# A change to a kernel

A Trainium2 kernel in Tile for eight cores. Each change is traced through the code before it is run; then its result is given, and at the end why.

## The inputs

From the reference program:

~~~python
D_MODEL = 1024
BATCH = 1
SEQ = 512
DEPTH = 1
GRID_W = 64
CTX_LEN = 256
RET_W = D_MODEL // 2
RET_HEADS = 4
RET_HEAD_DIM = RET_W // RET_HEADS
RET_CHUNK = 128
ROPE_BASE = 10000.0
ROPE_FREQS = RET_HEAD_DIM // 4
FNET_W = D_MODEL // 4
FNET_GROUPS = 4
FNET_GROUP_DIM = FNET_W // FNET_GROUPS
GMLP_W = D_MODEL // 4
GMLP_GROUPS = 4
GMLP_GROUP_DIM = GMLP_W // GMLP_GROUPS
GMLP_CHUNK = 128
N_BRANCH = 3
D_FF = 4 * D_MODEL
EPS = 1e-6
IN_W = 4 * RET_W + FNET_W + 2 * GMLP_W + N_BRANCH * D_MODEL
IN_SPLITS = (RET_W, 2 * RET_W, 3 * RET_W, 4 * RET_W, 4 * RET_W + FNET_W,
             4 * RET_W + FNET_W + GMLP_W, 4 * RET_W + FNET_W + 2 * GMLP_W)
kernel_name = "hybrid_retention_fourier_sgu_prefix_dit"
_first_inputs = setup_float32
_narrow_inputs = setup_float32
~~~

The reference program's inputs, by name, type and shape, before any split over the cores:

~~~text
x: bfloat16 [1, 512, 1024]
c: bfloat16 [1, 1024]
ctx: bfloat16 [1, 256, 1024]
c_ctx: bfloat16 [1024]
w_mod: bfloat16 [1, 1024, 6144]
b_mod: bfloat16 [1, 6144]
g_pre_mix: bfloat16 [1, 1024]
g_post_mix: bfloat16 [1, 1024]
g_pre_mlp: bfloat16 [1, 1024]
g_post_mlp: bfloat16 [1, 1024]
w_in: bfloat16 [1, 1024, 5888]
ret_decay_logit: bfloat16 [1, 2, 4]
sgu_w_s: bfloat16 [1, 4, 128, 128]
sgu_b_s: bfloat16 [1, 4, 128]
sgu_norm: bfloat16 [1, 256]
w_branch_a: bfloat16 [1, 512, 1024]
w_branch_b: bfloat16 [1, 256, 1024]
w_branch_c: bfloat16 [1, 256, 1024]
w_out: bfloat16 [1, 1024, 1024]
w_up: bfloat16 [1, 1024, 4096]
w_down: bfloat16 [1, 4096, 1024]
~~~

## The kernel

This version passes the check below.

~~~python
import numpy as np
import ml_dtypes
from concourse import mybir
import concourse.bass as bass
from concourse.masks import make_identity
BF = mybir.dt.bfloat16
F32 = mybir.dt.float32
ACT = mybir.ActivationFunctionType
ALU = mybir.AluOpType
AX = mybir.AxisListType
C8 = ("core_a", "core_b", "hbm")
GROUPS = [list(range(8))]
EPS = 1e-6
def input_shard_spec():
    ab = ("core_a", "core_b")
    return {
        "c": (None, C8),
        "c_ctx": (C8,),
        "w_mod": (None, C8, None),
        "ret_decay_logit": (None, None, ab),
        "sgu_w_s": (None, ab, None, None),
        "sgu_b_s": (None, ab, None),
        "sgu_norm": (None, ab),
        "w_branch_a": (None, None, C8),
        "w_branch_b": (None, None, C8),
        "w_branch_c": (None, None, C8),
        "w_out": (None, C8, None),
        "w_up": (None, None, C8),
        "w_down": (None, C8, None),
    }
def _tables():
    freqs = 10000.0 ** (-np.arange(32) / 32.0)
    shared = np.zeros((128, 400))
    fa = np.outer(freqs, np.arange(8))
    fb = np.outer(freqs, np.arange(64))
    for q in range(2):
        shared[64 * q:64 * q + 32, 0:8] = np.cos(fa)
        shared[64 * q:64 * q + 32, 8:16] = np.sin(fa)
        shared[64 * q + 32:64 * q + 64, 16:80] = np.cos(fb)
        shared[64 * q + 32:64 * q + 64, 80:144] = np.sin(fb)
    i = np.arange(64)
    shared[i + 64, 144 + i] = -1.0
    shared[i, 144 + i + 64] = 1.0
    jk = np.outer(i, i) * (2 * np.pi / 64)
    shared[0:64, 272:336] = np.cos(jk) / 8.0
    shared[0:64, 336:400] = -np.sin(jk) / 8.0
    per = np.zeros((2, 128, 778))
    p = np.arange(128)
    for half in range(2):
        for res in range(4):
            k = half * 256 + 4 * np.arange(64) + res
            th = (np.outer(p, k) % 512) * (2 * np.pi / 512)
            c, sn = np.cos(th) / np.sqrt(512.0), np.sin(th) / np.sqrt(512.0)
            per[half, :, res * 128:res * 128 + 128] = np.concatenate([c, sn], axis=1)
            if res == 1:
                per[half, :, 512:640] = np.concatenate([-sn, c], axis=1)
            if res == 3:
                per[half, :, 640:768] = np.concatenate([sn, -c], axis=1)
        per[half, :, 768:772] = shared[:, 4 * half:4 * half + 4]
        per[half, :, 772:776] = shared[:, 8 + 4 * half:12 + 4 * half]
        per[half, :, 776] = half * 256
    sel = np.zeros((8, 2, 128))
    for pp in range(2):
        for m in range(128):
            sel[2 * (m // 32) + pp, pp, m] = 1.0
    t = np.arange(512)
    ang = np.concatenate([np.outer(freqs, t // 64), np.outer(freqs, t % 64)], axis=0)
    ang = np.concatenate([ang, ang], axis=0)
    rope = np.concatenate([np.cos(ang), np.sin(ang)], axis=1).astype(ml_dtypes.bfloat16)
    return rope, shared[:, 144:400].astype(ml_dtypes.bfloat16), per.astype(ml_dtypes.bfloat16), sel.astype(ml_dtypes.bfloat16)
def kernel(tc, ins, outs):
    nc = tc.nc
    V, S, P, T, Y = nc.vector, nc.scalar, nc.gpsimd, nc.tensor, nc.sync
    rope_np, shared_np, per_np, sel_np = _tables()
    rope_d = nc.inline_tensor(rope_np, name="rope_tab")
    shared_d = nc.inline_tensor(shared_np, name="shared_tab")
    per_d = nc.inline_tensor(per_np, name="percore_tab")
    sel_d = nc.inline_tensor(sel_np, name="sel_tab")
    from contextlib import ExitStack
    with ExitStack() as es:
        pool = es.enter_context(tc.sbuf_pool(name="sb", bufs=1))
        psp = es.enter_context(tc.psum_pool(name="ps", bufs=8))
        es.enter_context(tc.manual_schedule())
        def sb(shape, dt, name, tag=None):
            return pool.tile(shape, dt, name=name, tag=tag or name)
        cnt = [0]
        def bank(shape=(128, 512), dt=F32):
            cnt[0] += 1
            return psp.tile(list(shape), dt, name=f"bk{cnt[0]}", tag="bk")
        def after(later, earlier, reason="pace"):
            tc.add_manual_dep(later.ins, earlier.ins.name,
                              mybir.DependencyInfo(mybir.DependencyClass.Sync, mybir.DependencyReason.DATA), reason=reason)
        R1 = sb([128, 8, 32], F32, "R1")
        R2 = sb([128, 8, 32], F32, "R2")
        G = sb([128, 8, 512], BF, "G")
        RY = [[sb([128, 8, 128], BF, f"RY{a}{i}") for i in range(2)] for a in range(2)]
        H = [[sb([128, 8, 128], BF, f"H{a}{i}") for i in range(2)] for a in range(2)]
        RV = [[sb([128, 8, 128], BF, f"RV{a}{i}") for i in range(2)] for a in range(2)]
        OG = [sb([128, 8, 256], BF, f"OG{i}") for i in range(2)]
        cc = es.enter_context(tc.collective(
            replica_groups=GROUPS, sems=17,
            shared_outs=[R1[:], R2[:], G[:]] + [t[:] for z in (RY, H, RV) for w in z for t in w] + [o[:] for o in OG]))
        sems = list(cc.sems)
        def gather(dst, src):
            s = sems.pop(0)
            inc = cc.remote_dma_broadcast_einops(dst, src, remote_sem=s, repeat="R p f -> S p R f")
            cc.wait_inc(s, inc, acquire=[dst])
        def a2a(dst, src):
            s = sems.pop(0)
            inc = cc.remote_dma_broadcast_einops(dst, src, remote_sem=s, rearrange="R p S f -> S p R f")
            cc.wait_inc(s, inc, acquire=[dst])
        cT = sb([128, 2], BF, "cT")
        xs = sb([128, 4, 1024], BF, "xs", "xs_h")
        cs = sb([128, 2, 1024], BF, "cs", "cs_h")
        wm = sb([128, 6144], BF, "wm", "wm_dd")
        wk = sb([128, 8, 128], BF, "wk")
        wv = sb([128, 8, 128], BF, "wv")
        wq = sb([128, 8, 128], BF, "wq")
        wg = sb([128, 8, 128], BF, "wg")
        wfuv = sb([128, 8, 3, 64], BF, "wfuv")
        wgt = [sb([128, 8, 128], BF, f"wgt{i}") for i in range(3)]
        per = sb([128, 778], BF, "per")
        sh = sb([128, 256], BF, "sh")
        rope = sb([128, 1024], BF, "rope")
        xo = sb([64, 1024], BF, "xo")
        wa = sb([128, 4, 128], BF, "wa")
        wbc = sb([128, 4, 128], BF, "wbc")
        wo = sb([128, 1024], BF, "wo")
        wup = sb([128, 8, 512], BF, "wup")
        wdn = sb([128, 4, 1024], BF, "wdn")
        xv = ins["x"][0].rearrange("(t p) d -> p t d", p=128)
        wupv = ins["w_up"][0].rearrange("(k p) n -> p k n", p=128)
        win = ins["w_in"][0].rearrange("(k p) n -> p k n", p=128)
        Y.dma_start(out=cT[:, 0:1], in_=ins["c"][0, :].rearrange("(p o) -> p o", o=1))
        S.dma_start(out=cT[:, 1:2], in_=ins["c_ctx"][:].rearrange("(p o) -> p o", o=1))
        wmd = S.dma_start(out=wm[:, 0:2048], in_=ins["w_mod"][0, :, 0:2048])
        S.preload_act_table_set("natural_log_exp_and_others")
        Y.dma_start(out=xs[:, 0, :], in_=xv[:, 0, :])
        for t in range(1, 4):
            Y.dma_start(out=xs[:, t, :], in_=xv[:, t, :])
        pid = Y.partition_id()
        hh = pid // 2
        half_ = pid % 2
        q_ = []
        def load(out, in_, win_=6, dep=None):
            d = Y.dma_start(out=out, in_=in_)
            if dep is not None:
                after(d, dep)
            elif len(q_) >= win_:
                after(d, q_[-win_])
            q_.append(d)
            return d
        base_b = sb([128, 1], BF, "base_b")
        Y.dma_start(out=base_b[:], in_=per_d[bass.ds(half_, 1), :, 776:777].rearrange("o p f -> p (o f)"))
        ident = sb([128, 128], BF, "ident")
        make_identity(nc, ident[:])
        vrow1 = sb([24, 128], BF, "vrow1")
        vrow2 = sb([56, 128], BF, "vrow2")
        bm = ins["b_mod"][0].rearrange("(j p) -> j p", p=128)
        P.dma_start(out=vrow1[0:16, :], in_=bm[0:16, :])
        P.dma_start(out=vrow1[16:24, :], in_=ins["g_pre_mix"][0].rearrange("(j p) -> j p", p=128))
        lgt = sb([128, 2], BF, "lgt")
        ws = sb([128, 128], BF, "ws")
        gnr = sb([128, 64], BF, "gnr")
        bsc = sb([128, 1], BF, "bsc")
        selt = sb([8, 2, 128], BF, "selt")
        def loads(first):
            load(wk[:], win[:, :, bass.ds(hh * 128 + 512, 128)], dep=first)
            load(wv[:], win[:, :, bass.ds(hh * 128 + 1024, 128)])
            load(cs[:], ins["ctx"][0].rearrange("(t p) d -> p t d", p=128))
            load(rope[:], rope_d[:])
            load(sh[:], shared_d[:])
            load(wq[:], win[:, :, bass.ds(hh * 128, 128)])
            for b_ in range(1, 4):
                load(wfuv[:, :, b_ % 3, :], win[:, :, bass.ds(hh * 64 + 2048 + 256 * (b_ % 3), 64)])
            load(wg[:], win[:, :, bass.ds(hh * 128 + 1536, 128)])
            load(ws[:], ins["sgu_w_s"][0, 0])
            load(gnr[:], ins["sgu_norm"][:].broadcast_to([128, 64]))
            load(bsc[:], ins["sgu_b_s"][0, 0].rearrange("(p o) -> p o", o=1))
            load(wgt[0][:], win[:, :, bass.ds(pid * 128 + 2816, 128)])
            for a in range(2):
                load(xo[32 * a:32 * a + 32], ins["x"][0, bass.ds(pid * 32 + 256 * a, 32), :])
            load(per[:], per_d[bass.ds(half_, 1)].rearrange("o p f -> p (o f)"))
            for i in range(1, 3):
                load(wgt[i][:], win[:, :, bass.ds(pid * 128 + 2816 + 1024 * i, 128)])
            load(wa[:], ins["w_branch_a"][0].rearrange("(k p) n -> p k n", p=128))
            load(wbc[0:64], ins["w_branch_b"][0].rearrange("(k p) n -> p k n", p=64))
            load(wbc[64:128], ins["w_branch_c"][0].rearrange("(k p) n -> p k n", p=64))
            load(selt[:], sel_d[:])
            load(vrow2[0:32, :], bm[16:48, :])
            for j, nm in enumerate(["g_post_mix", "g_pre_mlp", "g_post_mlp"]):
                load(vrow2[32 + 8 * j:40 + 8 * j, :], ins[nm][0].rearrange("(j p) -> j p", p=128))
            load(wo[:], ins["w_out"][0])
            load(wup[:, 0:4], wupv[:, 0:4])
        P.dma_start(out=lgt[:], in_=ins["ret_decay_logit"][0].rearrange("a b -> b a").broadcast_to([128, 2]))
        iot = sb([128, 640], F32, "iot", "iot_a")
        P.iota(iot[:], pattern=[[1, 640]], base=-384, channel_multiplier=-1, allow_small_or_imprecise_dtypes=True)
        wu = sb([128, 512], BF, "wu")
        V.memset(wu[:], 0.0)
        epst = sb([128, 1], F32, "epst")
        V.memset(epst[:], EPS)
        one_d = sb([128, 128], BF, "one_d")
        V.memset(one_d[:], 1.0 / 1024.0)
        one_h = sb([128, 128], BF, "one_h")
        V.memset(one_h[:], 1.0 / 128.0)
        ones = sb([128, 64], BF, "ones")
        V.memset(ones[:], 1.0)
        def rsq(out, in_, bias=None):
            if bias is None:
                S.activation(out=out, in_=in_, func=ACT.Ln)
            else:
                S.activation(out=out, in_=in_, func=ACT.Ln, bias=bias)
            S.activation(out=out, in_=out, func=ACT.Exp, scale=-0.5)
        WB = [bank()]
        def warm(n, w=512):
            for _ in range(n):
                T.matmul(WB[0][:, 0:w], lhsT=wu[:, 0:128], rhs=wu[:, 0:w], start=True, stop=True)
        vpid = V.partition_id()
        vhalf = vpid % 2
        ce = sb([128, 2], F32, "ce")
        cb = sb([128, 2], BF, "cb")
        s1 = sb([128, 32], F32, "s1")
        sA = sb([128, 6], F32, "sA")
        sB = sb([128, 6], F32, "sB")
        rr = sb([128, 6], F32, "rr")
        junk = sb([128, 512], BF, "junk")
        junk2 = sb([128, 512], BF, "junk2")
        xb = [None] * 4
        def src(t):
            return xs[:, t, :] if t < 4 else cs[:, t - 4, :]
        def squares(t):
            S.activation(out=junk[:], in_=src(t)[:, 0:512], func=ACT.Square, scale=1.0 / 32.0, accum_out=sA[:, t:t + 1])
            V.scalar_tensor_tensor(out=junk2[:], in0=src(t)[:, 512:1024], scalar=1.0 / 1024.0, in1=src(t)[:, 512:1024],
                                   op0=ALU.mult, op1=ALU.mult, accum_out=sB[:, t:t + 1])
        def rnorm(t):
            c = slice(t, t + 1)
            V.scalar_tensor_tensor(out=sA[:, c], in0=sA[:, c], scalar=EPS, in1=sB[:, c], op0=ALU.add, op1=ALU.add)
            S.activation(out=rr[:, c], in_=sA[:, c], func=ACT.Ln)
            S.activation(out=rr[:, c], in_=rr[:, c], func=ACT.Exp, scale=-0.5)
        dgr = sb([128, 2, 128], BF, "dgr")
        def dscale(t):
            V.tensor_scalar(out=dgr[:, t - 4, :], in0=ident[:], scalar1=rr[:, t:t + 1], scalar2=None, op0=ALU.mult)
        def scale_t(t, a, eng=1):
            d = src(t)[:, a * 512:a * 512 + 512]
            if eng:
                return V.tensor_scalar(out=d, in0=d, scalar1=rr[:, t:t + 1], scalar2=None, op0=ALU.mult)
            return S.activation(out=d, in_=d, func=ACT.Copy, scale=rr[:, t:t + 1])
        def trans(t):
            for k in range(8):
                T.transpose(xb[k // 2][:, k % 2, t * 128:t * 128 + 128], src(t)[:, k * 128:k * 128 + 128], ident[:])
        def stat(t0, t1):
            V.scalar_tensor_tensor(out=sA[:, t0:t1], in0=sA[:, t0:t1], scalar=EPS, in1=sB[:, t0:t1], op0=ALU.add, op1=ALU.add)
        warm(11)
        S.activation(out=ce[:], in_=cT[:], func=ACT.Exp, scale=-1.0)
        V.tensor_scalar(out=ce[:], in0=ce[:], scalar1=1.0, scalar2=None, op0=ALU.add)
        V.reciprocal(out=ce[:], in_=ce[:])
        V.tensor_tensor(out=cb[:], in0=cT[:], in1=ce[:], op=ALU.mult)
        squares(0)
        pv = bank([128, 64])
        pm = pv[:, 0:32].rearrange("p (a b) -> p a b", b=2)
        for j in range(16):
            T.matmul(pm[:, j, :], lhsT=wm[:, j * 128:j * 128 + 128], rhs=cb[:], start=True, stop=True)
        stat(0, 1)
        rsq(rr[:, 0:1], sA[:, 0:1])
        scale_t(0, 0)
        loads(scale_t(0, 1))
        S.copy(out=s1[:], in_=pv[:, 0:32])
        gather(R1[:], s1[:])
        for i in range(4):
            xb[i] = bank([128, 2, 512], BF)
        trans(0)
        squares(1)
        squares(2)
        stat(1, 3)
        rsq(rr[:, 1:3], sA[:, 1:3])
        squares(3)
        warm(7)
        T.matmul(pv[:, 32:56], lhsT=vrow1[:], rhs=ident[0:24, 0:24], start=True, stop=True)
        vT = sb([128, 80], F32, "vT")
        S.copy(out=vT[:, 0:24], in_=pv[:, 32:56])
        scale_t(1, 0)
        scale_t(1, 1)
        warm(2)
        trans(1)
        stat(3, 4)
        rsq(rr[:, 3:4], sA[:, 3:4])
        scale_t(2, 0)
        scale_t(2, 1)
        trans(2)
        scale_t(3, 0)
        scale_t(3, 1, 0)
        warm(1)
        trans(3)
        lx = sb([128, 2], F32, "lx")
        la = sb([128, 2], F32, "la")
        lg = sb([128, 2], F32, "lg")
        basef = sb([128, 1], F32, "basef")
        P.tensor_copy(out=basef[:], in_=base_b[:])
        P.tensor_scalar(out=lg[:], in0=lgt[:], scalar1=0.0, scalar2=None, op0=ALU.min)
        P.tensor_scalar(out=lx[:], in0=lg[:], scalar1=2.0, scalar2=None, op0=ALU.mult)
        P.tensor_tensor(out=lx[:], in0=lx[:], in1=lgt[:], op=ALU.subtract)
        m4 = sb([128, 4, 32], F32, "m4")
        m1 = sb([128, 32], F32, "m1")
        P.tensor_tensor(out=m4[:], in0=R1[:, 0:4, :], in1=R1[:, 4:8, :], op=ALU.add)
        P.tensor_tensor(out=m4[:, 0:2], in0=m4[:, 0:2], in1=m4[:, 2:4], op=ALU.add)
        P.tensor_tensor(out=m1[:], in0=m4[:, 0], in1=m4[:, 1], op=ALU.add)
        m1v = m1[:].rearrange("p (a b) -> p a b", b=2)
        P.tensor_tensor(out=m1v, in0=m1v, in1=vT[:, 0:16].unsqueeze(2).broadcast_to([128, 16, 2]), op=ALU.add)
        P.tensor_scalar(out=m1v[:, 8:16, :], in0=m1v[:, 8:16, :], scalar1=1.0, scalar2=None, op0=ALU.add)
        P.tensor_tensor(out=m1v[:, 8:16, :], in0=m1v[:, 8:16, :], in1=vT[:, 16:24].unsqueeze(2).broadcast_to([128, 8, 2]), op=ALU.mult)
        hT = sb([128, 8, 512], BF, "hT")
        hcT = sb([128, 8, 256], BF, "hcT")
        hq = sb([128, 8, 256], BF, "hq")
        nlg = sb([128, 1], F32, "nlg")
        bf_ = sb([128, 1], F32, "bf_")
        bb_ = sb([128, 1], F32, "bb_")
        c2 = sb([128, 1], F32, "c2")
        c3 = sb([128, 1], F32, "c3")
        S.activation(out=la[:], in_=lx[:], func=ACT.Exp)
        S.activation(out=la[:], in_=la[:], func=ACT.Ln, bias=1.0)
        P.tensor_tensor(out=lg[:], in0=lg[:], in1=la[:], op=ALU.subtract)
        P.tensor_scalar(out=nlg[:], in0=lg[:, 1:2], scalar1=-1.0, scalar2=None, op0=ALU.mult)
        P.tensor_scalar(out=bf_[:], in0=basef[:], scalar1=256.0, scalar2=lg[:, 0:1], op0=ALU.add, op1=ALU.mult)
        P.tensor_scalar(out=bb_[:], in0=basef[:], scalar1=-512.0, scalar2=nlg[:], op0=ALU.add, op1=ALU.mult)
        P.tensor_tensor(out=c2[:], in0=basef[:], in1=nlg[:], op=ALU.mult)
        P.tensor_scalar(out=c3[:], in0=basef[:], scalar1=lg[:, 0:1], scalar2=c2[:], op0=ALU.mult, op1=ALU.subtract)
        ms1 = sb([128, 640], F32, "ms1", "z0")
        P.tensor_scalar(out=ms1[:], in0=iot[:], scalar1=lg[:, 0:1], scalar2=c3[:], op0=ALU.mult, op1=ALU.add)
        def modul(dst, srcp, k, b, eng):
            if eng:
                V.tensor_scalar(out=dst, in0=srcp, scalar1=m1v[:, 8 + k, b:b + 1], scalar2=m1v[:, k, b:b + 1], op0=ALU.mult, op1=ALU.add)
            else:
                S.activation(out=dst, in_=srcp, func=ACT.Identity, scale=m1v[:, 8 + k, b:b + 1], bias=m1v[:, k, b:b + 1])
        KO = (0, 2, 1, 3, 6, 7, 4, 5)
        KC = (0, 4, 1, 5, 2, 6, 3, 7)
        for k, e in ((2, 1), (0, 0), (3, 1), (1, 0), (6, 1), (4, 0), (7, 1), (5, 1)):
            modul(hT[:, k, :], xb[k // 2][:, k % 2, :], k, 0, e)
        KT = bank()
        VB = bank([128, 4, 128])
        for k in KO:
            T.matmul(KT[:], lhsT=wk[:, k, :], rhs=hT[:, k, :], start=(k == 0), stop=(k == 5))
        for k in range(8):
            for t in range(4):
                T.matmul(VB[:, t, :], lhsT=hT[:, k, t * 128:t * 128 + 128], rhs=wv[:, k, :],
                         start=(k == 0 and t == 0), stop=(k == 7), skip_group_check=True)
        M = sb([128, 640], BF, "M")
        MC = sb([128, 384], BF, "MC")
        E1 = sb([128, 384], BF, "E1")
        E2 = sb([128, 384], BF, "E2")
        DK = 128.0 ** -0.5
        V.tensor_copy(out=hq[:], in_=hT[:, :, bass.ds(vhalf * 256, 256)])
        S.activation(out=E1[:], in_=iot[:, 256:640], func=ACT.Exp, scale=lg[:, 0:1], bias=bf_[:])
        squares(4)
        ks = sb([128, 512], BF, "ks")
        S.activation(out=ks[:], in_=KT[:], func=ACT.Copy, scale=DK)
        squares(5)
        kr = sb([128, 512], BF, "kr")
        kt = sb([128, 512], BF, "kt")
        cosf = rope[:, 0:512]
        sinf = rope[:, 512:1024]
        P.tensor_tensor(out=kr[:], in0=ks[:], in1=cosf, op=ALU.mult)
        rot = sh[:, 0:128]
        RK = bank()
        T.matmul(RK[:], lhsT=rot, rhs=ks[:], start=True, stop=True)
        ms2 = sb([128, 640], F32, "ms2", "z1")
        V.scalar_tensor_tensor(out=ms2[:], in0=iot[:], scalar=nlg[:], in1=ms1[:], op0=ALU.mult, op1=ALU.min)
        V.scalar_tensor_tensor(out=sA[:, 4:6], in0=sA[:, 4:6], scalar=EPS, in1=sB[:, 4:6], op0=ALU.add, op1=ALU.add)
        rsq(rr[:, 4:6], sA[:, 4:6])
        S.activation(out=M[:], in_=ms2[:], func=ACT.Exp, bias=c2[:])
        S.activation(out=E2[:], in_=iot[:, 256:640], func=ACT.Exp, scale=nlg[:], bias=bb_[:])
        dscale(4)
        dscale(5)
        V.tensor_tensor(out=kt[:], in0=RK[:], in1=sinf, op=ALU.mult)
        P.tensor_tensor(out=MC[:], in0=E1[:], in1=E2[:], op=ALU.add)
        P.tensor_tensor(out=kr[:], in0=kr[:], in1=kt[:], op=ALU.add)
        QB = bank([128, 256])
        for k in range(8):
            T.matmul(QB[:], lhsT=wq[:, k, :], rhs=hq[:, k, :], start=(k == 0), stop=(k == 7))
        cbk = [bank([128, 2, 256]) for _ in range(4)]
        for t in range(2):
            for k in KC:
                T.matmul(cbk[k // 2][:, k % 2, t * 128:t * 128 + 128], lhsT=src(4 + t)[:, k * 128:k * 128 + 128],
                         rhs=dgr[:, t, :], start=True, stop=True)
        qs = sb([128, 256], BF, "qs")
        S.copy(out=qs[:], in_=QB[:])
        vv = sb([128, 6, 128], BF, "vv")
        S.copy(out=vv[:, 0:4, :], in_=VB[:])
        for k in range(4):
            modul(hcT[:, k, :], cbk[k // 2][:, k % 2, :], k, 1, 0)
            modul(hcT[:, 4 + k, :], cbk[2 + k // 2][:, k % 2, :], 4 + k, 1, 1)
        RQ = bank([128, 256])
        T.matmul(RQ[:], lhsT=rot, rhs=qs[:], start=True, stop=True)
        UB = bank([128, 256])
        for c in range(2):
            for k in range(8):
                T.matmul(UB[:, 128 * c:128 + 128 * c], lhsT=hq[:, k, c * 128:c * 128 + 128],
                         rhs=wfuv[:, k, 1:3, :].rearrange("p b n -> p (b n)"), start=(k == 0), stop=(k == 7))
        qr = sb([128, 256], BF, "qr")
        qt = sb([128, 256], BF, "qt")
        uvg = sb([128, 256], F32, "uvg")
        ux = sb([128, 256], F32, "ux")
        GC = 2.0 * 0.7978845608028654
        V.tensor_tensor(out=qr[:], in0=qs[:], in1=cosf[:, bass.ds(vhalf * 256, 256)], op=ALU.mult)
        V.tensor_tensor(out=qt[:], in0=RQ[:], in1=sinf[:, bass.ds(vhalf * 256, 256)], op=ALU.mult)
        V.tensor_tensor(out=qr[:], in0=qr[:], in1=qt[:], op=ALU.add)
        V.tensor_scalar(out=ux[:], in0=UB[:], scalar1=-8.0, scalar2=None, op0=ALU.max)
        V.scalar_tensor_tensor(out=uvg[:], in0=ux[:], scalar=GC * 0.044715, in1=ux[:], op0=ALU.mult, op1=ALU.mult)
        V.scalar_tensor_tensor(out=uvg[:], in0=uvg[:], scalar=GC, in1=ux[:], op0=ALU.add, op1=ALU.mult)
        CB = bank([128, 4, 128])
        for k in KC:
            T.matmul(CB[:, 0:2, :].rearrange("p a b -> p (a b)"), lhsT=wk[:, k, :], rhs=hcT[:, k, :], start=(k == 0), stop=(k == 7),
                     skip_group_check=True)
            for t in range(2):
                T.matmul(CB[:, 2 + t, :], lhsT=hcT[:, k, t * 128:t * 128 + 128], rhs=wv[:, k, :],
                         start=False, stop=(k == 7), skip_group_check=True)
        kc = sb([128, 256], BF, "kc")
        S.activation(out=kc[:], in_=CB[:, 0:2, :].rearrange("p a b -> p (a b)"), func=ACT.Copy, scale=DK)
        S.copy(out=vv[:, 4:6, :], in_=CB[:, 2:4, :])
        pr = sb([128, 6, 256], BF, "pr")
        def scores(j2):
            b = bank([128, 2, 256])
            for jj in range(2):
                j = 2 * j2 + jj
                lhs = kr[:, j * 128:j * 128 + 128] if j < 4 else kc[:, (j - 4) * 128:(j - 4) * 128 + 128]
                T.matmul(b[:, jj, :], lhsT=lhs, rhs=qr[:], start=True, stop=True)
            return b
        def masked(j2, b):
            for jj in range(2):
                j = 2 * j2 + jj
                mk = M[:, 384 - 128 * j:640 - 128 * j] if j < 4 else MC[:, 128 - 128 * (j - 4):384 - 128 * (j - 4)]
                V.tensor_tensor(out=pr[:, j, :], in0=b[:, jj, :], in1=mk, op=ALU.mult)
        b0 = scores(0)
        b1 = scores(1)
        b2 = scores(2)
        FB = bank([128, 4, 64])
        for t in range(4):
            for k in range(8):
                T.matmul(FB[:, t, :], lhsT=hT[:, k, t * 128:t * 128 + 128], rhs=wfuv[:, k, 0, :], start=(k == 0), stop=(k == 7))
        b0s = sb([128, 2, 256], BF, "b0s")
        S.copy(out=b0s[:], in_=b0[:])
        for jj in range(2):
            P.tensor_tensor(out=pr[:, jj, :], in0=b0s[:, jj, :], in1=M[:, 384 - 128 * jj:640 - 128 * jj], op=ALU.mult)
        S.activation(out=uvg[:], in_=uvg[:], func=ACT.Exp, scale=-1.0)
        S.activation(out=uvg[:], in_=uvg[:], func=ACT.Ln, bias=1.0)
        S.activation(out=uvg[:], in_=uvg[:], func=ACT.Exp, scale=-1.0)
        masked(1, b1)
        masked(2, b2)
        fs = sb([128, 4, 64], F32, "fs")
        S.copy(out=fs[:], in_=FB[:])
        V.tensor_tensor(out=uvg[:], in0=uvg[:], in1=ux[:], op=ALU.mult)
        uv = uvg[:].rearrange("p (c x n) -> p c x n", c=2, x=2)
        sv = sb([128, 2], F32, "sv")
        for c in range(2):
            V.scalar_tensor_tensor(out=junk2[:, 0:64], in0=uv[:, c, 1, :], scalar=1.0 / 64.0, in1=uv[:, c, 1, :],
                                   op0=ALU.mult, op1=ALU.mult, accum_out=sv[:, c:c + 1])
        rsq(sv[:], sv[:], epst[:])
        fe = sb([128, 2, 64], F32, "fe")
        fd = sb([128, 2, 64], BF, "fd")
        f02 = sb([128, 2, 64], BF, "f02")
        vn = sb([128, 2, 64], BF, "vn")
        su = sb([128, 2, 64], BF, "su")
        for c in range(2):
            V.scalar_tensor_tensor(out=vn[:, c, :], in0=uv[:, c, 1, :], scalar=sv[:, c:c + 1], in1=gnr[:], op0=ALU.mult, op1=ALU.mult)
        P.tensor_tensor(out=fe[:], in0=fs[:, 0:2, :], in1=fs[:, 2:4, :], op=ALU.add)
        P.tensor_tensor(out=fd[:], in0=fs[:, 0:2, :], in1=fs[:, 2:4, :], op=ALU.subtract)
        P.tensor_tensor(out=f02[:, 0, :], in0=fe[:, 0, :], in1=fe[:, 1, :], op=ALU.add)
        P.tensor_tensor(out=f02[:, 1, :], in0=fe[:, 0, :], in1=fe[:, 1, :], op=ALU.subtract)
        wst = sb([128, 128], BF, "wst")
        bw = bank([128, 128], BF)
        T.transpose(bw[:], ws[:], ident[:])
        S.copy(out=wst[:], in_=bw[:])
        bscf = sb([128, 1], F32, "bscf")
        P.tensor_copy(out=bscf[:], in_=bsc[:])
        UG = bank([128, 256])
        for k in range(8):
            T.matmul(UG[:], lhsT=wg[:, k, :], rhs=hq[:, k, :], start=(k == 0), stop=(k == 7))
        th = sb([128, 256], F32, "th")
        gx = sb([128, 256], F32, "gx")
        V.tensor_scalar(out=gx[:], in0=UG[:], scalar1=-40.0, scalar2=None, op0=ALU.max)
        def gate_mm(b, i, k0, k1):
            for k in range(k0, k1):
                T.matmul(b[:], lhsT=wgt[i][:, k, :], rhs=hT[:, k, :], start=(k == 0), stop=(k == 7))
        OT = bank([128, 256])
        for j in range(6):
            T.matmul(OT[:], lhsT=vv[:, j, :], rhs=pr[:, j, :], start=(j == 0), stop=(j == 5))
        pk = sb([128, 512], BF, "pk")
        gate0 = bank()
        gate_mm(gate0, 0, 0, 2)
        SG = bank([128, 2, 64])
        for c in range(2):
            T.matmul(SG[:, c, :], lhsT=wst[:], rhs=vn[:, c, :], start=True, stop=True)
        osq = sb([128, 256], BF, "osq")
        S.activation(out=th[:], in_=gx[:], func=ACT.Exp, scale=-1.0)
        S.activation(out=th[:], in_=th[:], func=ACT.Ln, bias=1.0)
        S.activation(out=osq[:], in_=OT[:], func=ACT.Square)
        S.activation(out=th[:], in_=th[:], func=ACT.Exp, scale=-1.0)
        MS = bank([128, 256])
        T.matmul(MS[:], lhsT=one_h[:], rhs=osq[:], start=True, stop=True)
        FP = bank([64, 4, 128])
        T.matmul(FP[:, 1, :], lhsT=fd[:, 0, :], rhs=per[:, 128:256], start=True, stop=False)
        T.matmul(FP[:, 1, :], lhsT=fd[:, 1, :], rhs=per[:, 512:640], start=False, stop=True)
        T.matmul(FP[:, 3, :], lhsT=fd[:, 0, :], rhs=per[:, 384:512], start=True, stop=False)
        T.matmul(FP[:, 3, :], lhsT=fd[:, 1, :], rhs=per[:, 640:768], start=False, stop=True)
        T.matmul(FP[:, 0, :], lhsT=f02[:, 0, :], rhs=per[:, 0:128], start=True, stop=True)
        T.matmul(FP[:, 2, :], lhsT=f02[:, 1, :], rhs=per[:, 256:384], start=True, stop=True)
        V.tensor_tensor(out=gx[:], in0=gx[:], in1=th[:], op=ALU.mult)
        fp = sb([64, 4, 128], BF, "fp")
        S.copy(out=fp[:], in_=FP[:])
        bxo = bank([128, 8, 64], BF)
        for k in range(8):
            T.transpose(bxo[:, k, :], xo[:, k * 128:k * 128 + 128], ident[0:64, 0:64])
        xoT = sb([128, 8, 64], F32, "xoT")
        ST = bank([128, 256], BF)
        for c in range(2):
            V.scalar_tensor_tensor(out=su[:, c, :], in0=SG[:, c, :], scalar=bscf[:], in1=uv[:, c, 0, :], op0=ALU.add, op1=ALU.mult)
            T.transpose(ST[64:128, c * 128:c * 128 + 128], su[:, c, :], ident[:])
        FO = bank([64, 4, 64])
        T.matmul(FO[:], lhsT=sh[0:64, 128:192], rhs=fp[:, :, 0:64], start=True, stop=False)
        T.matmul(FO[:], lhsT=sh[0:64, 192:256], rhs=fp[:, :, 64:128], start=False, stop=True)
        gate_mm(gate0, 0, 2, 8)
        V.tensor_tensor(out=gx[:], in0=OT[:], in1=gx[:], op=ALU.mult)
        ro = sb([128, 256], F32, "ro")
        S.activation(out=ro[:], in_=MS[:], func=ACT.Ln, bias=epst[:])
        V.tensor_copy(out=pk[64:128, 256:512], in_=ST[64:128, :])
        S.activation(out=ro[:], in_=ro[:], func=ACT.Exp, scale=-0.5)
        S.copy(out=pk[0:64, 256:512].rearrange("p (j r) -> p r j", r=4), in_=FO[:])
        pkw = V.tensor_tensor(out=pk[:, 0:256], in0=gx[:], in1=ro[:], op=ALU.mult)
        S.copy(out=xoT[:], in_=bxo[:])
        gather(G[:], pk[:])
        load(wm[:, 2048:6144], ins["w_mod"][0, :, 2048:6144], dep=pkw)
        load(wup[:, 4:8], wupv[:, 4:8], dep=pkw)
        J = sb([128, 4, 32], F32, "J")
        for g in range(2):
            P.tensor_tensor(out=J[:, g, :], in0=ident[:, 64 * g:64 * g + 32], in1=ident[:, 64 * g + 32:64 * g + 64], op=ALU.add)
        P.tensor_tensor(out=J[:, 0, :], in0=J[:, 0, :], in1=J[:, 1, :], op=ALU.add)
        for g in range(1, 4):
            P.tensor_copy(out=J[:, g, :], in_=J[:, 0, :])
        gs = []
        for i in range(3):
            b = gate0 if i == 0 else bank()
            if i:
                gate_mm(b, i, 0, 8)
            g_ = sb([128, 512], BF, f"gs{i}")
            gz = sb([128, 640], F32, f"gzz{i}", ("z0", "z1", "iot_a")[i])
            for cs_ in ((slice(0, 512),) if i < 2 else (slice(0, 256), slice(256, 512))):
                V.tensor_scalar(out=gz[:, cs_], in0=b[:, cs_], scalar1=-40.0, scalar2=None, op0=ALU.max)
                S.activation(out=gz[:, cs_], in_=gz[:, cs_], func=ACT.Exp, scale=-1.0)
                S.activation(out=gz[:, cs_], in_=gz[:, cs_], func=ACT.Ln, bias=1.0)
                S.activation(out=g_[:, cs_], in_=gz[:, cs_], func=ACT.Exp, scale=-1.0)
            gs.append(g_)
        ma = sb([128, 512], BF, "ma")
        mb = sb([128, 512], BF, "mb")
        mc = sb([128, 512], BF, "mc")
        mg = sb([128, 512], BF, "mg")
        ddy = [[sb([128, 8, 4, 32], BF, f"ddy{a}{pp}") for pp in range(2)] for a in range(2)]
        s2 = sb([128, 32], F32, "s2")
        brs = []
        for a in range(2):
            BA, BB, BC = bank([128, 256]), bank([128, 256]), bank([128, 256])
            brs.append((BA, BB, BC))
            cols = slice(a * 256, a * 256 + 256)
            for h in range(4):
                T.matmul(BB[:], lhsT=wbc[0:64, h, :], rhs=G[0:64, 2 * h + a, 256:512], start=(h == 0), stop=(h == 3))
                T.matmul(BC[:], lhsT=wbc[64:128, h, :], rhs=G[64:128, 2 * h + a, 256:512], start=(h == 0), stop=(h == 3))
            for h in range(4):
                T.matmul(BA[:], lhsT=wa[:, h, :], rhs=G[:, 2 * h + a, 0:256], start=(h == 0), stop=(h == 3))
        def merge(a):
            BA, BB, BC = brs[a]
            cols = slice(a * 256, a * 256 + 256)
            V.tensor_tensor(out=mb[:, cols], in0=BB[:], in1=gs[1][:, cols], op=ALU.mult)
            V.tensor_tensor(out=ma[:, cols], in0=BA[:], in1=gs[0][:, cols], op=ALU.mult)
            V.tensor_tensor(out=mb[:, cols], in0=mb[:, cols], in1=ma[:, cols], op=ALU.add)
            V.tensor_tensor(out=mc[:, cols], in0=BC[:], in1=gs[2][:, cols], op=ALU.mult)
            V.tensor_tensor(out=mg[:, cols], in0=mb[:, cols], in1=mc[:, cols], op=ALU.add)
        def yproj(a):
            for pp in range(2):
                for q2 in range(2):
                    b = bank([128, 2, 8, 32])
                    for qq in range(2):
                        ct = 2 * (2 * q2 + qq) + pp
                        T.matmul(b[:, qq].rearrange("p s t -> p (s t)"), lhsT=wo[:, ct * 128:ct * 128 + 128], rhs=mg[:, a * 256:a * 256 + 256],
                                 start=True, stop=True)
                    dst = ddy[a][pp][:, :, 2 * q2:2 * q2 + 2, :].rearrange("p s q t -> p q s t")
                    if q2 == 0 and (a == 1 or pp == 1):
                        V.tensor_copy(out=dst, in_=b[:])
                    else:
                        yw = S.copy(out=dst, in_=b[:])
                a2a(RY[a][pp][:], ddy[a][pp][:].rearrange("p s q t -> p s (q t)"))
            return yw
        warm(3)
        merge(0)
        merge(1)
        yproj(0)
        vp2 = bank([128, 56], BF)
        T.transpose(vp2[:], vrow2[:], ident[0:56, 0:56])
        pm2 = bank([128, 32])
        for j in range(32):
            T.matmul(pm2[:, j:j + 1], lhsT=wm[:, 2048 + j * 128:2176 + j * 128], rhs=cb[:, 0:1], start=True, stop=True)
        S.copy(out=s2[:], in_=pm2[:])
        gather(R2[:], s2[:])
        s2w = yproj(1)
        S.copy(out=vT[:, 24:80], in_=vp2[:])
        m2 = sb([128, 32], F32, "m2")
        V.tensor_reduce(out=m2[:], in_=R2[:].rearrange("p r f -> p f r"), axis=AX.X, op=ALU.add)
        V.tensor_tensor(out=m2[:], in0=m2[:], in1=vT[:, 24:56], op=ALU.add)
        def nat(ap):
            return ap.rearrange("p (q b) -> p b q", b=2)
        def st(ap):
            return ap.rearrange("p (b q) -> p b q", b=2)
        gg1 = sb([128, 8], F32, "gg1")
        V.tensor_tensor(out=st(gg1[:]), in0=nat(m2[:, 0:8]), in1=nat(vT[:, 56:64]), op=ALU.mult)
        sc2 = sb([128, 8], F32, "sc2")
        V.scalar_tensor_tensor(out=st(sc2[:]), in0=nat(m2[:, 16:24]), scalar=1.0, in1=nat(vT[:, 64:72]), op0=ALU.add, op1=ALU.mult)
        sh2 = sb([128, 8], BF, "sh2")
        V.tensor_copy(out=sh2[:], in_=m2[:, 8:16])
        gg2 = sb([128, 8], BF, "gg2")
        V.tensor_tensor(out=gg2[:], in0=m2[:, 24:32], in1=vT[:, 72:80], op=ALU.mult)
        def bc_t(v, n):
            return v.unsqueeze(1).broadcast_to([128, n, 32])
        def bc_c(v):
            return v.unsqueeze(2).broadcast_to([128, v.shape[1], 32])
        def two(shape, dt, name):
            return [sb(shape, dt, f"{name}{a}") for a in range(2)]
        sq, sqx = two([128, 8, 32], BF, "sq"), two([128, 8, 32], BF, "sqx")
        yg, hx, x1b = two([128, 8, 32], BF, "yg"), two([128, 8, 32], BF, "hx"), two([128, 8, 32], BF, "x1b")
        x1 = two([128, 8, 32], F32, "x1")
        h2 = two([128, 8, 32], BF, "h2")
        re_, ry, rx = two([128, 32], F32, "re"), two([128, 32], BF, "ry"), two([128, 32], BF, "rx")
        MST = [None, None]
        ub = sb([128, 4], F32, "ub")
        grow = sb([128, 256], BF, "grow")
        ggT = sb([8, 128], BF, "ggT")
        def upbias():
            ubp = bank([128, 4])
            for f in range(4):
                for k in range(8):
                    T.matmul(ubp[:, f:f + 1], lhsT=wup[:, k, f * 128:f * 128 + 128], rhs=sh2[:, k:k + 1], start=(k == 0), stop=(k == 7))
            S.copy(out=ub[:], in_=ubp[:])
        GPB = bank([128, 512], BF)
        def gains0():
            T.transpose(GPB[0:8, 0:128], gg2[:], ident[:])
            S.copy(out=ggT[:], in_=GPB[0:8, 0:128])
        def gains1():
            GB = bank([128, 256])
            for pp in range(2):
                T.matmul(GB[:, pp * 128:pp * 128 + 128], lhsT=selt[:, pp, :], rhs=ggT[:], start=True, stop=True)
            S.copy(out=grow[:], in_=GB[:])
        def yfold(a):
            for pp in range(2):
                t4 = slice(4 * pp, 4 * pp + 4)
                YB = bank([128, 128])
                YBv = YB[:].rearrange("p (q t) -> p q t", q=4)
                for r in range(8):
                    T.matmul(YB[:], lhsT=ident[:], rhs=RY[a][pp][:, r, :], start=(r == 0), stop=(r == 7))
                S.activation(out=sq[a][:, t4, :], in_=YBv, func=ACT.Square)
                ybs.append((a, t4, YBv))
        def ygain(a):
            for a_, t4, YBv in ybs:
                if a_ == a:
                    V.tensor_tensor(out=yg[a][:, t4, :], in0=YBv, in1=bc_c(gg1[:, t4]), op=ALU.mult)
        ybs = []
        def ystat(a):
            MST[a] = bank([128, 2, 32])
            for sl in range(8):
                T.matmul(MST[a][:, 0, :], lhsT=one_d[:], rhs=sq[a][:, sl, :], start=(sl == 0), stop=(sl == 7))
        def ystat2(a):
            rsq_(MST[a][:, 0, :], ry[a], a)
        def rsq_(src_, dst, a):
            S.activation(out=re_[a][:], in_=src_, func=ACT.Ln, bias=epst[:])
            S.activation(out=dst[:], in_=re_[a][:], func=ACT.Exp, scale=-0.5)
        def resid(a):
            V.tensor_tensor(out=yg[a][:], in0=yg[a][:], in1=bc_t(ry[a][:], 8), op=ALU.mult)
            V.tensor_tensor(out=x1[a][:].rearrange("p (b q) t -> p b q t", b=2), in0=yg[a][:].rearrange("p (b q) t -> p b q t", b=2),
                            in1=xoT[:, :, 32 * a:32 * a + 32].rearrange("p (q b) t -> p b q t", b=2), op=ALU.add)
            S.activation(out=sqx[a][:], in_=x1[a][:], func=ACT.Square)
            P.tensor_copy(out=x1b[a][:], in_=x1[a][:])
            V.tensor_tensor(out=hx[a][:], in0=x1[a][:], in1=bc_c(sc2[:]), op=ALU.mult)
        def xstat(a):
            for sl in range(8):
                T.matmul(MST[a][:, 1, :], lhsT=one_d[:], rhs=sqx[a][:, sl, :], start=(sl == 0), stop=(sl == 7))
            rsq_(MST[a][:, 1, :], rx[a], a)
        def send(a):
            for pp in range(2):
                t4 = slice(4 * pp, 4 * pp + 4)
                w = V.tensor_tensor(out=h2[a][:, t4, :], in0=hx[a][:, t4, :], in1=bc_t(rx[a][:], 4), op=ALU.mult)
                gather(H[a][pp][:], h2[a][:, t4, :].rearrange("p q t -> p (q t)"))
            return w
        x1t = two([128, 256], BF, "x1t")
        def residt(a):
            XT = bank([128, 256], BF)
            for pp in range(2):
                for q in range(4):
                    T.transpose(XT[32 * q:32 * q + 32, pp * 128:pp * 128 + 128], x1b[a][:, 4 * pp + q, :], ident[:])
            V.tensor_copy(out=x1t[a][:], in_=XT[:])
        yfold(0)
        ystat(0)
        ystat2(0)
        ygain(0)
        yfold(1)
        resid(0)
        gains0()
        warm(1)
        ystat(1)
        xstat(0)
        ystat2(1)
        send(0)
        ygain(1)
        upbias()
        gains1()
        residt(0)
        resid(1)
        warm(2)
        xstat(1)
        lasth = send(1)
        residt(1)
        load(wdn[:], ins["w_down"][0].rearrange("(k p) n -> p k n", p=128), dep=lasth)
        ar = sb([128, 2, 4, 256], BF, "ar")
        aa = sb([128, 2, 4, 256], BF, "aa")
        def up(a):
            UPB = [bank([128, 2, 256]) for _ in range(2)]
            for pp in range(2):
                for q in range(4):
                    for f in range(4):
                        T.matmul(UPB[f // 2][:, f % 2, :], lhsT=wup[:, 2 * q + pp, f * 128:f * 128 + 128],
                                 rhs=H[a][pp][:, :, 32 * q:32 * q + 32], start=(pp == 0 and q == 0 and f % 2 == 0),
                                 stop=(pp == 1 and q == 3), skip_group_check=True)
            for f in range(4):
                S.activation(out=ar[:, a, f, :], in_=UPB[f // 2][:, f % 2, :], func=ACT.Relu, bias=ub[:, f:f + 1])
                V.tensor_tensor(out=aa[:, a, f, :], in0=ar[:, a, f, :], in1=ar[:, a, f, :], op=ALU.mult)
        dda = [[sb([128, 8, 4, 32], BF, f"dda{a}{pp}", f"ddy{a}{pp}") for pp in range(2)] for a in range(2)]
        ssz = sb([128, 2, 2], F32, "ssz")
        gz_ = two([128, 256], F32, "gz")
        rze = sb([128, 2], F32, "rze")
        rz = sb([128, 2], F32, "rz")
        oo = two([128, 256], BF, "oo")
        def down(a, pp, q2):
            b = bank([128, 2, 8, 32])
            for qq in range(2):
                ct = 2 * (2 * q2 + qq) + pp
                for f in range(4):
                    T.matmul(b[:, qq].rearrange("p s t -> p (s t)"), lhsT=wdn[:, f, ct * 128:ct * 128 + 128], rhs=aa[:, a, f, :],
                             start=(f == 0), stop=(f == 3))
            dst = dda[a][pp][:, :, 2 * q2:2 * q2 + 2, :].rearrange("p s q t -> p q s t")
            if q2 == 0:
                V.tensor_copy(out=dst, in_=b[:])
            else:
                S.copy(out=dst, in_=b[:])
                a2a(RV[a][pp][:], dda[a][pp][:].rearrange("p s q t -> p s (q t)"))
        def fold(a, pp):
            Y2 = bank([128, 128])
            for r in range(8):
                for q in range(4):
                    T.matmul(Y2[32 * q:32 * q + 32, :], lhsT=RV[a][pp][:, r, 32 * q:32 * q + 32], rhs=ident[:], start=(r == 0), stop=(r == 7))
            S.activation(out=junk[:, 0:128], in_=Y2[:], func=ACT.Square, scale=1.0 / 32.0, accum_out=ssz[:, a, pp:pp + 1])
            V.tensor_tensor(out=gz_[a][:, pp * 128:pp * 128 + 128], in0=Y2[:], in1=grow[:, pp * 128:pp * 128 + 128], op=ALU.mult)
        def zstat(a):
            ZB = bank([128, 1])
            for pp in range(2):
                T.matmul(ZB[:], lhsT=J[:].rearrange("p a b -> p (a b)"), rhs=ssz[:, a, pp:pp + 1], start=(pp == 0), stop=(pp == 1))
            S.activation(out=rze[:, a:a + 1], in_=ZB[:], func=ACT.Ln, bias=epst[:])
            S.activation(out=rz[:, a:a + 1], in_=rze[:, a:a + 1], func=ACT.Exp, scale=-0.5)
        def fin(a):
            V.scalar_tensor_tensor(out=oo[a][:], in0=gz_[a][:], scalar=rz[:, a:a + 1], in1=x1t[a][:], op0=ALU.mult, op1=ALU.add)
            gather(OG[a][:], oo[a][:])
            for q in range(4):
                (Y if a == 0 or q % 2 == 0 else S).dma_start(
                    out=outs[0][0, 256 * a:256 * a + 256, 256 * q:256 * q + 256].rearrange("(r t) n -> t r n", t=32),
                    in_=OG[a][32 * q:32 * q + 32])
        up(0)
        up(1)
        for pp in range(2):
            for q2 in range(2):
                down(0, pp, q2)
        down(1, 0, 0)
        down(1, 0, 1)
        fold(0, 0)
        down(1, 1, 0)
        fold(0, 1)
        down(1, 1, 1)
        zstat(0)
        fin(0)
        fold(1, 0)
        fold(1, 1)
        zstat(1)
        fin(1)
~~~

## The check

Each version is built for the chip and then run in the instruction-level simulator with its race detector on. The run must end, and the outputs must be finite and agree with the reference within bounds. A version can fail by a data race, a semaphore race, a deadlock, NaN or inf, wrong values, a read of memory that it has not written, or a refusal by the build. The simulator fills memory that was never written with NaN and refuses most reads of bytes that still belong to an earlier tile. Tile gives a tile its slot at its first write; tiles of one tag take their slots in the order in which the code first writes them, while other ready work may be reordered; a deadlock over slots is found when the kernel is built.

## Change 1, to the kernel above

~~~diff
--- before.py
+++ after.py
@@ -3,6 +3,8 @@
 from concourse import mybir
 import concourse.bass as bass
 from concourse.masks import make_identity
+from concourse.libnrt import PhysicalAddress, get_dma_mask_from_physical, logical_to_physical_core_id
+from concourse.kernels.custom_comms.operand import DstId, remote_transfer
 BF = mybir.dt.bfloat16
 F32 = mybir.dt.float32
 ACT = mybir.ActivationFunctionType
@@ -105,6 +107,22 @@
             s = sems.pop(0)
             inc = cc.remote_dma_broadcast_einops(dst, src, remote_sem=s, repeat="R p f -> S p R f")
             cc.wait_inc(s, inc, acquire=[dst])
+        def p2p(writes, engines, arrived):
+            sem = sems.pop(0)
+            for arm in tc.SwitchCoreId([mybir.EngineType.Pool], n=512):
+                me = arm.logical % 8
+                here = int(arm) % 128
+                taken, out = 0, []
+                for to, src, dst in writes(me):
+                    there = logical_to_physical_core_id(arm.logical - me + to, arm.node_id_4, trn_type="TRN2")
+                    free = get_dma_mask_from_physical(here, there) & ~taken
+                    mine = sum(1 << e for e in [e for e in range(16) if free >> e & 1][:engines])
+                    taken |= mine
+                    pa = PhysicalAddress.from_phys(there)
+                    out.append(remote_transfer(dst_ids=[DstId(rid=pa.rid, pnc=pa.pnc)], dma_engine_mask=mine,
+                                               remote_sem=sem.sem, src=src, dst=dst))
+                cc.remote_dma_fused(out)
+                arrived(sem, me)
         def a2a(dst, src):
             s = sems.pop(0)
             inc = cc.remote_dma_broadcast_einops(dst, src, remote_sem=s, rearrange="R p S f -> S p R f")
@@ -761,11 +779,13 @@
             S.activation(out=rz[:, a:a + 1], in_=rze[:, a:a + 1], func=ACT.Exp, scale=-0.5)
         def fin(a):
             V.scalar_tensor_tensor(out=oo[a][:], in0=gz_[a][:], scalar=rz[:, a:a + 1], in1=x1t[a][:], op0=ALU.mult, op1=ALU.add)
-            gather(OG[a][:], oo[a][:])
-            for q in range(4):
-                (Y if a == 0 or q % 2 == 0 else S).dma_start(
-                    out=outs[0][0, 256 * a:256 * a + 256, 256 * q:256 * q + 256].rearrange("(r t) n -> t r n", t=32),
-                    in_=OG[a][32 * q:32 * q + 32])
+            p2p(lambda me: [(0, oo[a][:], OG[a][:, me, :])], 8,
+                lambda sem, me: cc.wait_inc(sem, 64, acquire=[OG[a][:]]) if me == 0 else None)
+            with tc.If(pid == 0):
+                for q in range(4):
+                    Y.dma_start(
+                        out=outs[0][0, 256 * a:256 * a + 256, 256 * q:256 * q + 256].rearrange("(r t) n -> t r n", t=32),
+                        in_=OG[a][32 * q:32 * q + 32])
         up(0)
         up(1)
         for pp in range(2):
~~~

### Trace

1. The diff, in its order.
- Imports: `PhysicalAddress`, `get_dma_mask_from_physical`, `logical_to_physical_core_id`, `DstId`, `remote_transfer`. Names only.
- New helper `p2p(writes, engines, arrived)`: pops one entry of `sems`, opens `tc.SwitchCoreId([Pool], n=512)`, builds a list of remote transfers per arm, fires `cc.remote_dma_fused(out)`, calls `arrived(sem, me)`.
- `fin(a)`: `gather(OG[a][:], oo[a][:])` becomes a send of `oo[a]` to core 0's `OG[a][:, me, :]`, with a wait for 64 in arms where `me == 0`. The four output DMAs move under `tc.If(pid == 0)`, all on `Y`. Buffers: `OG0`, `OG1`, `oo0`, `oo1`, `outs[0]`. No PSUM bank, tag or SBUF tile is added.

2. Semaphore supply. `sems=17`. Pops in code order: R1 (1), G (2), RY00 and RY01 (4), R2 (5), RY10 and RY11 (7), H00, H01, H10, H11 (11), RV00, RV01, RV10, RV11 (15), then `fin(0)` and `fin(1)` (17). The old gather popped one per `fin`; `p2p` also pops one, outside the arm loop. The list ends exactly empty, and no two streams share an entry. Closed.

3. Shapes and coverage. `oo[a]` is [128, 256] BF. `OG[a]` is [128, 8, 256], so `OG[a][:, me, :]` is [128, 256], the same 512 bytes per partition on both sides. `to = 0` for every sender, so `there` comes from `arm.logical - me + 0`, the first core of the sender's group of eight. Core 0 writes plane 0 into itself, core 3 plane 3, core 7 plane 7. The eight planes are disjoint and cover `OG[a]`. The target is distinct for a = 0 and a = 1, so the second round cannot overwrite the first while it is read out. Closed.

4. Is plane `me` the plane the store expects? The old gather's pattern `R p f -> S p R f` put sender rank R in the middle dimension. The new code puts `arm.logical % 8` there. The store has `"(r t) n -> t r n", t=32`, so plane r supplies rows 256a + 32r to 256a + 32r + 31. The residual on core r loads `pid * 32 + 256 * a`, so rank must equal `pid`. `pid == 0` and `me == 0` must name the same core; both are the logical rank modulo the group as written. Numbers for core 5, a = 1: rows 416 to 447 both ways. Closed.

5. The increment count. `cc.wait_inc(sem, 64, ...)` on core 0. Each sender makes one transfer; `taken = 0`, so `free` is the whole route mask and `mine` is its lowest eight bits, or fewer if the mask has fewer. By the Trainium skill on DMA semaphores, each participating engine's last descriptor is a strongly ordered +1, landing after that engine's data. Eight engines from eight senders give 8 × 8 = 64. If remote increments follow that count, 64 is met only when every engine of every sender has landed, so no early pass exists. A mask narrower than eight would leave the count short and core 0 would hang. The contents of `get_dma_mask_from_physical` and the increment rule of `remote_dma_fused` are left out; nothing printed gives a short mask. The 64 agrees with the one count that the lines allow.

6. Could the 64 be mixed with other increments? The entry is popped for this call alone, and senders target only core 0. On cores 1 to 7 that semaphore receives nothing and no wait is placed on it. No semaphore race follows from the printed lines.

7. Ordering on the send side. `oo[a]` is written by `V.scalar_tensor_tensor` just before `p2p`; `remote_transfer(... src=src ...)` carries the source pattern through `cc.remote_dma_fused`, a traced operation, so the read after write is a tile dependency. `oo0` and `oo1` are separate tiles and are not rewritten. A late read of the source therefore has no later writer. Closed.

8. Ordering on the receive side. `cc.wait_inc(sem, 64, acquire=[OG[a][:]])` marks `OG[a]` as acquired, and the four `Y.dma_start` reads follow it. The dependency runs from the acquire in the `me == 0` arm to the Sync DMA. Cores with another `me` skip both acquire and store. Question: does a nonzero core read an unacquired `OG`? The store is under `tc.If(pid == 0)`, so it does not. Closed for both sides.

9. Does the wait block anything needed for its own completion? On core 0 the Pool stream waits within `fin(0)` after core 0 has fired its own plane. All four RV sends precede `fin(0)` in code, since `down(1, 1, 1)` comes first. `fold(1, *)` and `zstat(1)` use TensorE, ScalarE and VectorE. Other cores reach `fin(0)` from RV data already sent by core 0, and do not wait there. For a = 1 the same holds. No cycle is visible.

10. The conditional. `pid = Y.partition_id()` lives on the Sync engine, and the body now has only `Y.dma_start`; the former `S.dma_start` for odd q at a = 1 is gone. So the condition register and the conditional instructions share an engine, and no Scalar instruction needs a Sync register. `OG[a][32q:32q+32]` still starts at 0, 32, 64, 96 and writes a [32, 8, 256] view. DMA from SBUF to DRAM is legal on this queue.

11. Who writes `outs[0]` on cores 1 to 7? Before, every core wrote all 512 × 1024 elements; now only core 0 does. If each core has its own output buffer and all are compared, seven buffers stay unwritten and read back as NaN. If the result is taken from one core's buffer, or the buffer is common, core 0's full copy suffices. Eight unordered writers passing earlier hints at separate buffers, but does not show which are compared. Printed lines carry `input_shard_spec` and no output specification, so this point is left open. For core 0 itself the output is complete: a = 0 rows 0 to 255, a = 1 rows 256 to 511, four column quarters each.

12. Instruction neighbours. The removed gather left with its own `wait_inc`, replaced in the `me == 0` arm. The 512 arms add Pool code, but each core runs one arm. A remote write beside a crossbar transpose is a hazard by the Trainium skill; this kernel issues no DMA transpose, only TensorE ones. Closed.

13. Weighing. Data placement, semaphore supply, receive order and absence of a cycle all close. Two points stay open: which cores' outputs are compared (it would show as NaN), and whether each route mask has eight engines (a short one would hang). The riskiest new access is core 0's store of `OG[a]` filled by seven remote cores, closed by `cc.wait_inc(sem, 64, acquire=[OG[a][:]])`. The printed lines show no certain fault, so the forecast leans narrowly to a pass, with an unwritten output on the other cores as the chief alternative.

Verdict before the run: it passes the check (chance of passing: 52 in 100).

### Result

The version passed the check.

## Why change 1 passed

A near version deadlocked:

~~~text
concourse.bass_interp.DeadlockException: Deadlock detected!
 Core 3 deadlocked waiting for Sem97 (barrier_Pool_Activation_PE_DVE_SP_release), sem=0 is_ge 1 in instruction I-4583
 Core 3 deadlocked waiting for Sem97 (barrier_Pool_Activation_PE_DVE_SP_release), sem=0 is_ge 1 in instruction I-4581
~~~

From that version to this one:

~~~diff
--- before.py
+++ after.py
@@ -108,5 +108,5 @@
             inc = cc.remote_dma_broadcast_einops(dst, src, remote_sem=s, repeat="R p f -> S p R f")
             cc.wait_inc(s, inc, acquire=[dst])
-        def p2p(writes, engines):
+        def p2p(writes, engines, arrived):
             sem = sems.pop(0)
             for arm in tc.SwitchCoreId([mybir.EngineType.Pool], n=512):
@@ -123,5 +123,5 @@
                                                remote_sem=sem.sem, src=src, dst=dst))
                 cc.remote_dma_fused(out)
-            return sem
+                arrived(sem, me)
         def a2a(dst, src):
             s = sems.pop(0)
@@ -780,6 +780,6 @@
         def fin(a):
             V.scalar_tensor_tensor(out=oo[a][:], in0=gz_[a][:], scalar=rz[:, a:a + 1], in1=x1t[a][:], op0=ALU.mult, op1=ALU.add)
-            sem = p2p(lambda me: [(0, oo[a][:], OG[a][:, me, :])], 8)
-            cc.wait_inc(sem, 64, acquire=[OG[a][:]])
+            p2p(lambda me: [(0, oo[a][:], OG[a][:, me, :])], 8,
+                lambda sem, me: cc.wait_inc(sem, 64, acquire=[OG[a][:]]) if me == 0 else None)
             with tc.If(pid == 0):
                 for q in range(4):
~~~

The weakest place is the count on the seven cores that receive nothing. Every core sends to core 0, `there` being `logical_to_physical_core_id(arm.logical - me + to, ...)` with `to = 0`. Only core 0's semaphore gains 64 from these sends.

The deciding rule comes from the tools. By default `cc.wait_inc` executes nothing; it declares that a count will arrive on this core, and the end of the kernel waits for every declared count. Arms may declare different totals, and the join pads the smaller ones up to the largest.

The passing version declares inside the arm, through `arrived(sem, me)` and `if me == 0 else None`. Core 0's 64 comes from its senders. On cores 1 to 7 the join supplies the total, so nothing stays owed. Core 0's store under `tc.If(pid == 0)` follows the join and waits for 64 through `acquire=[OG[a][:]]`.

The near version has `return sem` and, after the switch, `cc.wait_inc(sem, 64, acquire=[OG[a][:]])` on every core. Core 3 is promised 64 that nobody sends. Its message shows I-4583 and I-4581 waiting for the barrier release Sem97 at 0. The message names neither the engine that fails to reach that barrier nor the semaphore that holds it. The diff changes only where the count is declared, so the missing 64 is what holds that engine. The same wait on a chip is not run.

The trace in hindsight. The forecast was right. The pass was reached without the point that decides it: the trace never asked what becomes of the declared 64 on cores 1 to 7 after the join.

Step 6 is false in "no wait is placed on it": the join pads those cores to 64, and the end of the kernel waits for that total. Step 9 is false in "the Pool stream waits within `fin(0)`": by default `cc.wait_inc` holds no engine, so only later users of `OG[a]` and the end of the kernel wait. Step 8's "skip both acquire and store" holds only for the declaration in the arm: after the join every core carries the padded total, and only the store is skipped.

The 17 pops in step 2, the 64 in step 5 and rows 416 to 447 in step 4 recount correctly. The mask width and increment rule in step 5 rested on left-out lines, and step 11 left the compared outputs open. The pass settles both for the simulator only.

To carry over. When an all-core gather becomes a send to one core, check that the count is declared only in the arm of the core that receives it: a declaration after the switch leaves every other core owing a count at the kernel's end.
